# A change to a kernel

A Trainium2 kernel in raw Bass. Each change is traced through the code before it is run; then its result is given, and at the end why.

## The inputs

From the reference program:

~~~python
D_MODEL = 1024
BATCH = 1
SEQ = 256
DEPTH = 2
DN_ALPHA = (2.0 * DEPTH) ** 0.25
DN_BETA = (8.0 * DEPTH) ** -0.25
LN_EPS = 1e-5
NEG_INF = -1e30
D_FF = 256 * ((8 * D_MODEL // 3 + 255) // 256)
MACARON_WEIGHT = 0.5
CONV_CH = D_MODEL
CONV_WIDTH = 31
SSM_D_INNER = D_MODEL
SSM_HEAD_DIM = 64
SSM_HEADS = SSM_D_INNER // SSM_HEAD_DIM
SSM_GROUPS = 4
SSM_HEADS_PER_GROUP = SSM_HEADS // SSM_GROUPS
SSM_STATE = 128
SSM_CONV_WIDTH = 4
SSM_CHUNK = 256
SSM_CONV_DIM = SSM_D_INNER + 2 * SSM_GROUPS * SSM_STATE
NSA_HEAD_DIM = 64
NSA_HEADS = D_MODEL // NSA_HEAD_DIM
NSA_KV_HEADS = 4
NSA_GQA = NSA_HEADS // NSA_KV_HEADS
CMP_LEN = 32
CMP_STRIDE = 16
CMP_HIDDEN = 2 * NSA_HEAD_DIM
SEL_BLOCK = 64
N_SELECT = 16
WINDOW = 512
Q_BLOCK = 64
FORCED_SCORE = 1e4
ROPE_THETA = 10000.0
N_BRANCH = 3
A_IN = 2 * CONV_CH
B_IN = 2 * SSM_D_INNER + 2 * SSM_GROUPS * SSM_STATE + SSM_HEADS
C_IN = NSA_HEADS * NSA_HEAD_DIM + 6 * NSA_KV_HEADS * NSA_HEAD_DIM + 3 * NSA_HEADS
def setup_inputs(seed=0):
    out = dict(first_inputs(seed))
    for name, value in second_inputs(seed + 1).items():
        if name != "x":
            out[name + "_2"] = value
    return out
def setup_inputs(seed=0):
    import zlib
    import numpy as np
    out = dict(_drawn_inputs(seed))
    spreads = {}
    factors = {'ada_b': 8.0,
     'conv_a_b': 8.0,
     'norm_a_g': 8.0,
     'norm_a_b': 8.0,
     'ssm_conv_b': 8.0,
     'ssm_a_log': 2.668,
     'ssm_d': 6.433,
     'ssm_norm_w': 8.0,
     'cmp_pe_k': 8.0,
     'cmp_pe_v': 8.0,
     'cmp_k_w1': 8.0,
     'cmp_k_w2': 8.0,
     'cmp_v_w1': 4.925,
     'cmp_v_w2': 4.173,
     'norm_mix_2': 3.054,
     'att_q_norm_2': 8.0,
     'att_k_norm_2': 8.0,
     'att_sinks_2': 61.792,
     'm_head_norm_2': 7.019}
    for name, (base, spread) in spreads.items():
        noise = np.random.default_rng([zlib.crc32(name.encode()), seed]).standard_normal(out[name].shape)
        drawn = base * np.exp(spread * noise) if base else spread * noise
        out[name] = __import__('jax').numpy.asarray(drawn.astype(out[name].dtype))
    for name, factor in factors.items():
        out[name] = (out[name] * factor).astype(out[name].dtype)
    return out
~~~

## The kernel

This version passes the check below. Parts that the changes do not touch are left out, as marked.

~~~python
from contextlib import ExitStack
import numpy as np
import concourse.bass as bass
from concourse import mybir
F32 = mybir.dt.float32
F32R = mybir.dt.float32r
BF16 = mybir.dt.bfloat16
ALU = mybir.AluOpType
ACT = mybir.ActivationFunctionType
AX = mybir.AxisListType.X
P = 128
S = 256
D = 1024
ND = D // P
DEPTH = 2
RING = 9
HIGH = 3
FF = 2816
NF = FF // P
FF2 = 4096
NF2 = FF2 // P
TAPS_A, TAPS_B = 31, 4
NXB = 16
# ... lines 24 to 27 left out
C_MIX = C_FFN0 + 3 * NF
C_GLU = C_MIX
C_XBC = C_GLU + 16
C_Z = C_XBC + 16
C_SMALL = C_Z + 8
C_Q = C_SMALL + 1
# ... lines 34 to 36 left out
C_KW = C_KS + 2
C_VS = C_KW + 2
C_VW = C_VS + 2
C_GA = C_VW + 2
C_CK = C_GA + 8
C_CV = C_CK + 2
C_PA = C_CV + 2
C_SSM = C_PA + 4
C_ATT = C_SSM + 12
C_PC = C_ATT + 16
C_WO = C_PC + 8
C_FFN1 = C_WO + 8
N1 = C_FFN1 + 3 * NF
# ... lines 50 to 62 left out
def mix1(i):
    if i < C_CK:
        return i - C_MIX
    if i < C_ATT:
        return C_CK - C_MIX + [gate_b(n) for n in range(8)].index(i)
    return C_CK - C_MIX + 8 + (i - C_ATT) // 2
# ... lines 69 to 74 stand in the diff
    for name, n in parts:
        out[name] = at
        at += n
    out["all"] = at
    return out
PAR1 = offsets([("ada_b", 72), ("ln_g", 24), ("ln_b", 24), ("aw", ND * TAPS_A), ("ab", 8), ("ag", 8), ("abb", 8),
                ("xw", NXB * TAPS_B), ("xb", NXB), ("nw", 8), ("dsk", 8), ("dtb", 1), ("alog", 1),
# ... lines 82 to 88 left out
def constants():
# ... lines 90 to 110 left out
    for par in range(2):
        for m in range(P):
            dup[par, par * 64 + m % 64, m] = 1.0
# ... lines 114 to 116 left out
    half = 32
    inv = (10000.0 ** (-np.arange(half, dtype=f) / f(half))).astype(f)
# ... lines 119 to 151 left out
class Stream:
# ... lines 153 to 158 left out
    def uses(self, slot):
        return (self.n - slot + RING - 1) // RING
    def landed_value(self, l, i, rounds=0):
        return 16 * (self.landed_before(i % RING) + l * self.uses(i % RING) + i // RING + 1 + rounds)
    def done_value(self, l, i, rounds=0):
        return self.done_before() + l * self.n + i + 1 + RING + rounds * RING
# ... lines 165 to 171 stand in the diff
    dtt=1, dttc=1, acs=1, acsc=1, xt=4, xdt=4, cb=4, cbm=4, bc=16, ee=16, arg=16, mm=16, yh=16, ysil=8, bnorm=8,
    cs=2, cmx=2, cex=2, cp=2, ct=2, ptc=2, sc=16, nmx=16, ex=16, pr=16, tr=16, ptt=16, oc=4)
SIGNALS2 = dict(
    layer_done=1, par=16, usq=16, uvar=2, usd=2, copied=11, hsq=4, hvar=9, hsd=9, qn=5, rotp=5, rope=5, dup=1,
    dupc=1, fexp=1, mt=1, rt=1, mtc=1, qk=4, qkm=4, bc=4, me=4, arg=4, ee=4, mm=4, num=4, absd=4, hh=4, hm=4,
    sc=4, nmx=4, ex=4, pr=4, tr=4, ptt=4, pv=4, oc=2, gcopy=8, outsg=1, outm=8, relu=NF2, hid=NF2, hidhi=NF2, hidlo=NF2, xres=8,
    umod=16, uhi=16, ulo=16, hi=2 * NF2 + MIX2, lo=NF2, lo_g=NF2 + MIX2, aside=16, back=16)
class Buffers:
    pass
def memory(nc, ctx):
# ... lines 182 to 193 left out
    m.h, m.uhi = tiles(h[:], ND), tiles(hparts[:], ND)
    u, ulo = typed_twice("u", ND * S)
    m.u, m.ulo = tiles(u[:], ND), tiles(ulo[:], ND)
    eb = sb("eb", 2048)
    pt, ptr = typed_twice("pt", 4096)
    ap_ = sb("ap", ND * (S + TAPS_A - 1))
    ac, acr = typed_twice("ac", ND * S)
    xp = sb("xp", NXB * (S + TAPS_B - 1))
    xc = sb("xc", NXB * S)
# ... lines 203 to 216 left out
    m.par = sb("par", PAR1["all"])
# ... lines 218 to 224 left out
    m.ada = [buf[:, k * 1024:(k + 1) * 1024] for buf, n in ((xc, 4), (z, 2), (qr, 2)) for k in range(n)]
# ... lines 226 to 231 left out
    m.apad = tiles(ap_[:], ND)
    m.merged = tiles(ap_[:, 0:ND * S], ND)
    m.ac = tiles(ac[:], ND)
    m.oT = m.ac
    m.xpad = tiles(xp[:], NXB)
    m.xdt = xp[:, 0:2048].rearrange("p (a f) -> p a f", a=2)
    m.yb = tiles(xp[:, 2048:4096], ND)
    m.xc = tiles(xc[:], NXB)
    m.pcmp = xc[:, 0:1024].rearrange("p (a h n) -> p a h n", a=2, h=16)
    m.ptc = xc[:, 1024:2048].rearrange("p (g t) -> p g t", g=4)
# ... lines 242 to 268 left out
    m.gate_b = tiles(xc[:, 2048:4096], ND)
# ... lines 270 to 273 left out
    m.sd, m.rs = st[:, 0:256], st[:, 256:512]
# ... lines 275 to 278 left out
    m.qk_raw = [ac[:, i * 256:(i + 1) * 256] for i in range(5)]
# ... lines 280 to 287 left out
    m.vm = xc[:, 0:1024].rearrange("p (a f) -> p a f", a=2)
    m.om = tiles(xc[:, 1024:2048], 4)
# ... lines 290 to 293 left out
    m.qkm = xc[:, 2048:2816].rearrange("p (b t) -> p b t", b=2)
    m.em = xc[:, 2816:3328].rearrange("p (b t) -> p b t", b=2)
    m.den = xc[:, 3328:3840].rearrange("p (b t) -> p b t", b=2)
# ... lines 297 to 300 left out
    at = (i % RING) * 1024 + k * P
    return m.ring[:, at + a:at + b]
def high_of(m, i):
    return m.high[:, (i % HIGH) * 1024:(i % HIGH + 1) * 1024]
def low_of(m, i):
    return m.low[:, (i % RING) * 1024:(i % RING + 1) * 1024]
def chunk_of(m, i):
    return m.ring[:, (i % RING) * 1024:(i % RING + 1) * 1024]
def product3(mm, out, m, i, k, xh, xl, start, stop, cols=(0, P), **kw):
    a, b = k * P + cols[0], k * P + cols[1]
    hi, lo = high_of(m, i)[:, a:b], low_of(m, i)[:, a:b]
    mm(out, hi, xh, start=start, stop=False, **kw)
    mm(out, hi, xl, start=False, stop=False, **kw)
    return mm(out, lo, xh, start=False, stop=stop, **kw)
def product3_tokens(mm, out, m, i, k, xh, xl, start, stop, cols=(0, P)):
    a, b = k * P + cols[0], k * P + cols[1]
    hi, lo = high_of(m, i)[:, a:b], low_of(m, i)[:, a:b]
    mm(out, xh, hi, start=start, stop=False)
    mm(out, xl, hi, start=False, stop=False)
    return mm(out, xh, lo, start=False, stop=stop)
def two(ps, bank, a=0, n=256):
    return ps[:, bank, a:a + 2 * n].rearrange("p (n t) -> p n t", n=2)
def stream_weights(sp, m, source, stream):
    def load(l, i, rounds=0):
        src = source[bass.ds(l * stream.n + i + rounds * RING, 1)].rearrange("a p n -> (a p) n")
        at = (i % RING) * 1024
        sp.dma_start(m.ring[:, at:at + 1024], src).then_inc(stream.landed[i % RING], 16)
# ... lines 328 to 346 left out
def tensor1(nc, t, m, sem, stream, ada):
    ps, con = m.ps, m.con_of
    landed, done = stream.landed, stream.done
    mm = nc.tensor.matmul
    def layer(l):
        at = lambda name, k: l * SIGNALS1[name] + k
# ... lines 353 to 360 stand in the diff
                last = product3(mm, out, m, i, k, m.uhi[:, k], m.ulo[:, k], start=k == 0, stop=k == ND - 1)
            return last
        def accumulate_ones(bank, src, signal, k0, ones):
            for n in range(ND):
                t.wait_ge(sem[signal], at(signal, k0 + n + 1))
                last = mm(ps[:, bank, 0:S], ones, src[:, n], start=n == 0, stop=n == ND - 1)
            return last
        def layer_norm(at, src, sq, mu_bank, var_bank, resid_k):
            accumulate_ones(mu_bank, src, resid_k[0], resid_k[1], con("mean")).then_inc(sem["mu"], 1)
# ... lines 370 to 372 left out
        def ffn(q, cb, per):
# ... lines 374 to 377 left out
            def up(i, f, fk, rounds=0):
                for c in range(2):
                    t.wait_ge(sem["lo"], at("lo", 2 * NF * q + 2 * fk + c + 1))
                    for k in range(ND):
                        if f == 0 and c == 0:
                            t.wait_ge(sem["ulo"], at("ulo", 16 * q + k + 1))
                        last = product3(mm, ps[:, 4 + f % 3, c * S:(c + 1) * S], m, i + c, k, m.uhi_ffn[:, k], m.ulo[:, k],
# ... lines 385 to 391 stand in the diff
                                 m.hidlo[:, f % 3], start=False, stop=last, skip_group_check=True)
                x.then_inc(done, 1)
            up(cb, 0, 0)
            with t.Fori(0, 18 // per) as it:
                for j in range(per):
                    up(cb + 2 + 3 * j, 1 + j, per * it + 1 + j)
# ... lines 398 to 400 left out
            for f in range(19, NF):
# ... lines 402 to 408 left out
        for n in range(8):
            if n >= 4:
                t.wait_ge(sem["glu"], at("glu", n - 3))
            project(C_GLU + 2 * n, ps[:, unit(j), 0:S]).then_inc(done, 1)
            project(C_GLU + 2 * n + 1, ps[:, unit(j), S:2 * S]).then_inc(done, 1)
            j += 1
        for n in range(12):
            if n < 4:
                t.wait_ge(sem["glu"], at("glu", n + 5))
            else:
                t.wait_ge(sem["copied"], at("copied", n - 3))
            project(C_XBC + 2 * n, ps[:, unit(j), 0:S]).then_inc(done, 1)
# ... lines 421 to 427 stand in the diff
                                m.ulo[:, k, a * P:(a + 1) * P], start=k == 0, stop=k == ND - 1, cols=(0, 48))
        for k in range(ND):
            last = product3(mm, ps[0:16, unit(j), S:2 * S], m, C_SMALL, k, m.uhi[:, k], m.ulo[:, k],
                            start=k == 0, stop=k == ND - 1, cols=(64, 80))
        last.then_inc(done, 1)
        j += 1
        for n in range(8):
            t.wait_ge(sem["copied"], at("copied", 10 + n))
            project(C_Q + 2 * n, ps[:, unit(j), 0:S]).then_inc(done, 1)
            project(C_Q + 2 * n + 1, ps[:, unit(j), S:2 * S]).then_inc(done, 1)
            j += 1
        accumulate_ones(0, m.ac, "aconv", 0, con("mean")).then_inc(sem["mu"], 1)
        for b in range(2):
# ... lines 441 to 447 stand in the diff
                                               m.uhi[:, k, a * P:(a + 1) * P], m.ulo[:, k, a * P:(a + 1) * P],
                                               start=k == 0, stop=k == ND - 1)
                last.then_inc(done, 1)
            j += 1
            if b == 0:
                rms(1, m.sq_a, 1)
        for n in range(4):
            t.wait_ge(sem["copied"], at("copied", 20 + n))
# ... lines 456 to 459 left out
        for n in range(8):
            if n >= 2:
                t.wait_ge(sem["gcopy"], at("gcopy", n - 1))
            project(C_GA + n, ps[:, 2 + n % 2, 0:S]).then_inc(done, 1)
        def out_product(i, out, src):
            t.wait_ge(landed[i % RING], landed_at(i))
            for k in range(ND):
                last = mm(out, chunk_tile(m, i, k), src[:, k], start=k == 0, stop=k == 7)
            last.then_inc(done, 1)
        def project_a(n):
# ... lines 470 to 472 left out
            out_product(C_PA + n, ps[:, n, 0:S], m.ac)
        for b in range(2):
            for g in range(4):
                t.wait_ge(sem["rope"], at("rope", 4 * b + g + 1))
                src = m.kraw[:, b, g // 2]
                mm(ps[:, unit(j), 0:S], c1("dup", P, (g % 2) * P), src, start=True, stop=True)
                mm(ps[:, unit(j), S:2 * S], c1("rdup", P, (g % 2) * P), src, start=True, stop=True)\
# ... lines 480 to 482 left out
        for b in range(2):
            t.wait_ge(sem["kpe"], at("kpe", b + 1))
            for c in range(2):
                i = C_CK + 2 * b + c
# ... lines 487 to 495 left out
        mm(ps[:, unit(j), 0:60], m.par[:, PAR1["w2k"]:PAR1["w2k"] + P], m.gk, start=True, stop=True)\
# ... lines 497 to 505 left out
        for g in range(4):
            last = mm(ps[:, unit(j), g * 64:(g + 1) * 64], m.gr[:, g].rearrange("p r n -> p (r n)"),
                      m.par[:, PAR1["w2v"]:PAR1["w2v"] + 64], start=True, stop=True)
# ... lines 509 to 530 left out
        for h in range(4):
# ... lines 532 to 540 left out
            for n in range(4):
                f = 4 * (h % 2) + n
                last = nc.tensor.transpose(ps[:, unit(j), n * P:(n + 1) * P],
                                           m.xc[:, f, (h // 2) * P:(h // 2 + 1) * P], con("ident"))
# ... lines 545 to 555 left out
        for g in range(4):
# ... lines 557 to 560 left out
            B, C = m.xc[:, 8 + g], m.xc[:, 12 + g]
# ... lines 562 to 564 left out
            for r in range(4):
# ... lines 566 to 581 left out
                if r == 1:
# ... lines 583 to 586 left out
                    project(gate_b(2 * g), ps[:, unit(j), 0:S]).then_inc(done, 1)
                    j += 1
                elif r == 2:
                    t.wait_ge(sem["arg"], at("arg", 4 * g + 1))
                    out_product(C_SSM + 3 * g + 1, ps[:, unit(j), 0:S], m.ac)
                    j += 1
                elif r == 3:
                    t.wait_ge(sem["gcopy"], at("gcopy", 9 + 2 * g))
                    project(gate_b(2 * g + 1), ps[:, unit(j), 0:S]).then_inc(done, 1)
# ... lines 596 to 599 left out
        for a in range(2):
# ... lines 601 to 606 left out
            for h in range(16):
                lo = 64 * (h % 2)
                o = (h // 2) * 16
                last = mm(ps[:, unit(j + h % 2), o:o + CMP], m.qr[lo:lo + 64, h // 2, a * P:(a + 1) * P],
                          kcmp[lo:lo + 64, h // 4], start=True, stop=True)
# ... lines 612 to 623 left out
        def scores(i):
# ... lines 625 to 628 left out
            for r in range(4):
                h = 4 * g + r
                lo = 64 * (h % 2)
                last = mm(score_view(ps, i, a)[:, place_of(r)], m.qr[lo:lo + 64, h // 2, a * P:(a + 1) * P],
                          m.kr[lo:lo + 64, b, g, 0:kl], start=True, stop=True)
# ... lines 634 to 644 left out
        def values(i2):
# ... lines 646 to 653 left out
            for b in range(2):
                for k in range(a + 1):
                    for par in range(2):
                        last = mm(o[64 * par:64 * par + 64, :, a * P:(a + 1) * P],
                                  m.vt[:, b, k, g * 64:(g + 1) * 64],
                                  m.ptt[:, (2 * i2 + b) % 4, k, 2 * par:2 * par + 2], start=False, stop=a == 1 and b == 1 and k == 1,
# ... lines 660 to 664 left out
        for i in range(16):
# ... lines 666 to 670 left out
            if i % 2 == 0:
                if i >= 2:
                    t.wait_ge(sem["outm"], at("outm", 8 + i // 2))
                project(C_ATT + i, ps[:, 1, 0:S]).then_inc(done, 1)
            else:
# ... lines 676 to 678 left out
                out_product(C_ATT + i, ps[:, 1, 0:S], m.yb)
# ... lines 680 to 710 left out
def scalar1(nc, a, m, sem, stream, par_source, aside):
# ... lines 712 to 714 left out
    def layer(l):
        at = lambda name, k: l * SIGNALS1[name] + k
        landed_at = lambda i, rounds=0: stream.landed_value(l, i, rounds)
        done_at = lambda i, rounds=0: stream.done_value(l, i, rounds)
        par = lambda name, at=0, n=1: m.par[:, PAR1[name] + at:PAR1[name] + at + n]
        gate = lambda i, n: m.mod[:, (3 * i + 2) * 8 + n:(3 * i + 2) * 8 + n + 1]
        bank = lambda j: 4 + j % 4
        a.wait_ge(sem["layer_done"], at("layer_done", 1))
        a.dma_start(m.par[:], par_source[bass.ds(l, 1)].rearrange("a p n -> (a p) n")).then_inc(sem["par"], 16)
        def high(i, rounds=0):
            act(high_of(m, i), chunk_of(m, i), ACT.Copy).then_inc(sem["hi"], 1)
# ... lines 726 to 729 left out
        def high_u(i, dst):
            for n in range(ND):
                a.wait_ge(sem["umod"], at("umod", 8 * i + n + 1))
                act(dst[:, n], m.u[:, n], ACT.Copy).then_inc(sem["uhi"], 1)
# ... lines 734 to 737 left out
        def ffn(q, cb, per):
# ... lines 739 to 742 left out
            def hidden_high(f, fk):
                a.wait_ge(sem["hid"], at("hid", q * NF + fk + 1))
                act(m.hidhi[:, f % 3], m.hid[:, f % 3], ACT.Copy).then_inc(sem["hidhi"], 1)
            def step(i, f, fk, rounds=0):
                silu(i, f, rounds)
                later_high(i + 3, rounds)
                hidden_high(f, fk)
# ... lines 750 to 767 left out
        def squares(k, src, dst, signal, k0, var_bank):
            for n in range(ND):
                a.wait_ge(sem[signal], at(signal, k0 + n + 1))
                act(dst[:, n], src[:, n], ACT.Square).then_inc(sem["sq"], 1)
# ... lines 772 to 775 left out
        first_highs(C_MIX)
# ... lines 777 to 780 left out
        high_u(1, m.uhi)
        j = 0
        for n in range(8):
            later_high(C_GLU + 2 * n + 3)
            a.wait_ge(done, done_at(C_GLU + 2 * n + 1))
# ... lines 786 to 788 left out
            later_high(C_GLU + 2 * n + 4)
            j += 1
        copied = sem["copied"]
        for n in range(8):
            later_high(C_XBC + 2 * n + 3)
            a.wait_ge(done, done_at(C_XBC + 2 * n + 1))
            act(m.xpad[:, 2 * n:2 * n + 2, TAPS_B - 1:], two(ps, bank(j)), ACT.Copy).then_inc(copied, 1)
            later_high(C_XBC + 2 * n + 4)
            j += 1
        for n in range(4):
            later_high(C_Z + 2 * n + 3)
            a.wait_ge(done, done_at(C_Z + 2 * n + 1))
            act(m.z[:, 2 * n:2 * n + 2], two(ps, bank(j)), ACT.Silu).then_inc(copied, 1)
            later_high(C_Z + 2 * n + 4)
            j += 1
        a.wait_ge(done, done_at(C_SMALL))
        act(m.gates, two(ps, bank(j), 0, 48), ACT.Sigmoid)
        act(m.dtraw, ps[0:16, bank(j), S:2 * S], ACT.Identity, bias=par("dtb")[0:16]).then_inc(copied, 1)
        later_high(C_SMALL + 3)
        j += 1
        for n in range(4):
            later_high(C_Q + 2 * n + 3)
            a.wait_ge(done, done_at(C_Q + 2 * n + 1))
            act(m.qr[:, 2 * n:2 * n + 2], two(ps, bank(j)), ACT.Copy, scale=0.125).then_inc(copied, 1)
            later_high(C_Q + 2 * n + 4)
            j += 1
        for b, dst in enumerate((m.kc, m.vc)):
            later_high(C_KC + 2 * b + 3)
            a.wait_ge(done, done_at(C_KC + 2 * b + 1))
            for par_ in range(2):
                for nxt in range(2):
                    last = act(dst[64 * nxt:64 * nxt + 64, par_::2, 0:S - nxt],
                               two(ps[64 * par_:64 * par_ + 64], bank(j))[:, :, nxt:S], ACT.Copy)
            last.then_inc(copied, 1)
            later_high(C_KC + 2 * b + 4)
            j += 1
        for b in range(2):
            later_high(C_KS + 2 * b + 3)
            a.wait_ge(done, done_at(C_KS + 2 * b + 1))
            act(m.kraw[:, b], two(ps, bank(j)), ACT.Copy).then_inc(copied, 1)
            later_high(C_KS + 2 * b + 4)
            j += 1
        for n in range(ND):
            a.wait_ge(sem["cent"], at("cent", 8 + n + 1))
            act(m.sq_a[:, n], m.ac[:, n], ACT.Square).then_inc(sem["sq"], 1)
        for b in range(2):
            later_high(C_VS + 2 * b + 3)
            a.wait_ge(done, done_at(C_VS + 2 * b + 1))
            act(m.vt[:, b], two(ps, bank(j)), ACT.Copy).then_inc(copied, 1)
            later_high(C_VS + 2 * b + 4)
# ... lines 839 to 842 left out
        for n in range(ND):
            a.wait_ge(sem["anrs"], at("anrs", n + 1))
            act(m.ac[:, n], m.ac[:, n], ACT.Silu, scale=par("ag", n), bias=par("abb", n)).then_inc(sem["anorm"], 1)
        for n in range(NXB):
            if n % 2 == 0:
                a.wait_ge(done, done_at(C_GA + n // 2))
                act(m.gate_a[:, n // 2], ps[:, 2 + n // 2 % 2, 0:S], ACT.Copy).then_inc(sem["gcopy"], 1)
                if n // 2 + 3 < 8:
                    later_high(C_GA + n // 2 + 3)
            a.wait_ge(sem["xconv"], at("xconv", n + 1))
            act(m.xc[:, n], m.xc[:, n], ACT.Silu).then_inc(sem["xsilu"], 1)
# ... lines 854 to 865 left out
        act(m.aexp[0:16], par("alog")[0:16], ACT.Exp)
# ... lines 867 to 870 left out
        for n in range(2):
            later_high(gate_b(n))
# ... lines 873 to 877 left out
        for h in range(16):
            a.wait_ge(sem["arg"], at("arg", h + 1))
            act(m.ee[:, h % 2], m.ee[:, h % 2], ACT.Exp).then_inc(sem["ee"], 1)
            if h % 2 == 1:
                a.wait_ge(done, done_at(gate_b(h // 2)))
                act(m.gate_b_raw[h // 2], ps[:, bank(j + 8 * (h // 4) + (3, 7)[h % 4 // 2]), 0:S], ACT.Copy)\
                    .then_inc(sem["gcopy"], 1)
                if h // 2 < 7:
                    later_high(gate_b(h // 2) + 3)
# ... lines 887 to 889 left out
        for n in range(8):
            last = act(m.gate_b[:, n], m.gate_b_raw[n], ACT.Sigmoid)
# ... lines 892 to 920 left out
        for i in range(16):
# ... lines 922 to 926 left out
            if i % 2 == 0:
                a.wait_ge(done, done_at(C_ATT + i))
                act(m.gate_c[:, i // 2], ps[:, 1, 0:S], ACT.Copy).then_inc(sem["gcopy"], 1)
                if i < 14:
                    later_high(C_ATT + 2 + i)
# ... lines 932 to 965 left out
def vector1(nc, v, m, sem, stream, ada):
    ps, con = m.ps, m.con_of
    landed, done = stream.landed, stream.done
    tt, ts, stt = nc.vector.tensor_tensor, nc.vector.tensor_scalar, nc.vector.scalar_tensor_tensor
    def layer(l):
        at = lambda name, k: l * SIGNALS1[name] + k
        landed_at = lambda i, rounds=0: stream.landed_value(l, i, rounds)
        done_at = lambda i, rounds=0: stream.done_value(l, i, rounds)
        par = lambda name, at=0, n=1: m.par[:, PAR1[name] + at:PAR1[name] + at + n]
        c1 = lambda name, n=P, at=0: m.conb[:, CON1[name] + at:CON1[name] + at + n]
        bank = lambda j: 4 + j % 4
        HIGHS = 3 * NF + MIX1
        def low(i, count):
            v.wait_ge(sem["hi"], at("hi", count))
            tt(low_of(m, i), chunk_of(m, i), high_of(m, i), ALU.subtract).then_inc(sem["lo"], 1)
# ... lines 981 to 985 left out
        v.wait_ge(sem["par"], at("par", 16))
        tt(m.mod[:, 0:24], m.raw[:, 24:48], par("ada_b", 0, 24), ALU.add)
# ... lines 988 to 990 left out
        def modulate(i):
            for n in range(ND):
                last = ts(m.u[:, n], m.h[:, n], m.sc1[:, 8 * i + n:8 * i + n + 1],
                          m.mod[:, 24 * i + n:24 * i + n + 1], ALU.mult, ALU.add)
                last.then_inc(sem["umod"], 1)
        def low_u(i, uhi):
            for n in range(ND):
                v.wait_ge(sem["uhi"], at("uhi", 8 * i + n + 1))
                tt(m.ulo[:, n], m.u[:, n], uhi[:, n], ALU.subtract).then_inc(sem["ulo"], 1)
# ... lines 1000 to 1003 left out
        def centre(k, src, bank_, k0):
            v.wait_ge(sem["mu"], at("mu", k + 1))
            for n in range(ND):
                tt(src[:, n], src[:, n], ps[:, bank_, 0:S], ALU.subtract).then_inc(sem["cent"], 1)
        def inverse_root(k):
            v.wait_ge(sem["sd"], at("sd", k + 1))
            nc.vector.reciprocal(m.rs, m.sd)
            v.drain()
        def norm(i, at, bank_):
            centre(at[0], m.h, bank_, 0)
            if i == 1:
                first_lows(1, C_FFN1)
            inverse_root(at[1])
            for n in range(ND):
                tt(m.h[:, n], m.h[:, n], m.rs, ALU.mult)
            v.drain()
            for n in range(ND):
                last = ts(m.h[:, n], m.h[:, n], par("ln_g", 8 * i + n), par("ln_b", 8 * i + n), ALU.mult, ALU.add)
# ... lines 1022 to 1026 left out
        def ffn(q, cb, per):
            low_u(2 * q, m.uhi_ffn)
            def hidden(f, fk):
                v.wait_ge(sem["silu"], at("silu", q * NF + fk + 1))
                tt(m.hid[:, f % 3], ps[:, 4 + f % 3, S:2 * S], m.silu[:, f % 3], ALU.mult)\
                    .then_inc(sem["hid"], 1)
            def hidden_low(f, fk):
                v.wait_ge(sem["hidhi"], at("hidhi", q * NF + fk + 1))
                tt(m.hidlo[:, f % 3], m.hid[:, f % 3], m.hidhi[:, f % 3], ALU.subtract)\
# ... lines 1036 to 1041 left out
            with v.Fori(0, 18 // per) as it:
                g = ada.group(l, q, it)
                for j in range(per):
                    i, f, fk = cb + 3 + 3 * j, 1 + j, per * it + 1 + j
                    hidden(f, fk)
                    low(i + 3, HIGHS * q + 3 * fk + 4)
                    hidden_low(f, fk)
# ... lines 1049 to 1051 left out
                    low(i + 5, HIGHS * q + 3 * fk + 6)
# ... lines 1053 to 1066 left out
        tt(m.mod[:, 24:72], m.raw[:], par("ada_b", 24, 48), ALU.add)
        v.drain()
        scale_and_gate(1)
        scale_and_gate(2)
        norm(0, (0, 0), 4)
        v.nop().then_inc(sem["normed"], 1)
        modulate(1)
# ... lines 1074 to 1086 stand in the diff
                        ts(dst[:, n], src[:, n, 0:S], par(w, n * taps), par(b, n), ALU.mult, ALU.add)
                    else:
# ... lines 1089 to 1112 stand in the diff
        cos, sin = c1("cos", S), c1("sin", S)
        for n in range(4):
            v.wait_ge(sem["rotp"], at("rotp", n + 1))
            q, tmp = m.qr[:, 2 * n:2 * n + 2], m.sg[:, 2 * (n % 2):2 * (n % 2) + 2]
            tt(tmp, two(ps, bank(j)), both(sin), ALU.mult)
            tt(q, q, both(cos), ALU.mult)
# ... lines 1119 to 1153 left out
        def add_branch(branch, n, y, chunk):
            g = (m.gate_b, m.gate_c)[branch - 1][:, n]
# ... lines 1156 to 1201 left out
        for n in range(ND):
            v.wait_ge(sem["yh"], at("yh", 4 * (n // 2) + 4))
            stt(m.yb[:, n], m.xc[:, n], par("dsk", n), ps[:, n // 2, (n % 2) * S:(n % 2 + 1) * S], ALU.mult, ALU.add)
# ... lines 1205 to 1207 left out
        inverse_root(2)
        for n in range(ND):
            stt(m.yb[:, n], m.yb[:, n], par("nw", n), m.rs, ALU.mult, ALU.mult).then_inc(sem["bnorm"], 1)
# ... lines 1211 to 1213 left out
        for a in range(2):
# ... lines 1215 to 1222 left out
            tt(p, p, wide(m.cst[:, 0, a], 16, CMP), ALU.subtract).then_inc(sem["cmx"], 1)
# ... lines 1224 to 1262 left out
        for i in range(16):
# ... lines 1264 to 1266 left out
            if i % 2 == 1:
                add_branch(1, i // 2, ps[:, 1, 0:S], C_ATT + i)
# ... lines 1269 to 1277 left out
        v.nop().then_inc(sem["layer_done"], 1)
# ... lines 1279 to 1284 left out
def gpsimd1(nc, g, m, sem, stream, ada, ada_source):
# ... lines 1286 to 1297 left out
    def layer(l):
        at = lambda name, k: l * SIGNALS1[name] + k
        def low_down(i, q, fk):
            g.wait_ge(sem["hi"], at("hi", (3 * NF + MIX1) * q + i_of(fk)))
            nc.gpsimd.tensor_tensor(low_of(m, i), chunk_of(m, i), high_of(m, i), ALU.subtract)\
                .then_inc(sem["lo_g"], 1)
        i_of = lambda fk: 3 * fk + 5
        def ffn(q, cb, per):
            each = 8 // (2 * per // 3)
            g.wait_ge(sem["umod"], at("umod", 16 * q + 1))
# ... lines 1308 to 1315 left out
                            load_later(ada.group(l, q, it + 1), k)
            with g.Fori(0, 18 // per - 1) as it:
                steps(it, True)
            steps(18 // per - 1, False)
            for f in range(19, 21):
                low_down(cb + 3 * f + 4, q, f)
            g.wait_ge(sem["hi"], at("hi", (3 * NF + MIX1) * q + 3 * NF))
# ... lines 1323 to 1329 stand in the diff
                .then_inc(sem["lo_g"], 1)
        ffn(1, C_FFN1, 6)
    with g.Fori(0, DEPTH) as l:
        layer(l)
def log1p(nc, v, y, z, z2, out, p):
    tt, ts, stt = nc.vector.tensor_tensor, nc.vector.tensor_scalar, nc.vector.scalar_tensor_tensor
# ... lines 1336 to 1352 left out
def tensor2(nc, t, m, sem, stream):
# ... lines 1354 to 1356 left out
    def layer(l):
        at = lambda name, k: l * SIGNALS2[name] + k
# ... lines 1359 to 1362 left out
        def project(i, out, cols=(0, P)):
            t.wait_ge(sem["lo_g"], at("lo_g", i + 1))
            for k in range(ND):
                if i == E_Q:
                    t.wait_ge(sem["ulo"], at("ulo", k + 1))
                last = product3(mm, out, m, i, k, m.uhi[:, k], m.ulo[:, k], start=k == 0, stop=k == ND - 1, cols=cols)
            return last
        def token_major(i, bank, width, col):
            t.wait_ge(sem["lo_g"], at("lo_g", i + 1))
            for a in range(2):
                for k in range(ND):
                    last = product3_tokens(mm, ps[:, bank, a * width + col:a * width + col + P], m, i, k,
                                           m.uhi[:, k, a * P:(a + 1) * P], m.ulo[:, k, a * P:(a + 1) * P],
# ... lines 1376 to 1394 left out
        t.wait_ge(sem["copied"], at("copied", 1))
# ... lines 1396 to 1398 left out
        t.wait_ge(sem["copied"], at("copied", 2))
        j = pair(E_QM, j)
        t.wait_ge(sem["copied"], at("copied", 3))
        j = pair(E_KM, j)
        for q in range(2):
            t.wait_ge(sem["copied"], at("copied", 4 + q))
# ... lines 1405 to 1407 left out
        t.wait_ge(sem["copied"], at("copied", 6))
        j = pair(E_OM, j)
        t.wait_ge(sem["copied"], at("copied", 7))
# ... lines 1411 to 1417 left out
        for n in range(5):
            if n < 4:
                t.wait_ge(sem["copied"], at("copied", 8 + n))
# ... lines 1421 to 1445 left out
        def scores(i):
# ... lines 1447 to 1449 left out
            for r in range(4):
                lo = 64 * (r % 2)
                last = mm(score_view(ps, i, a)[:, place_of(r)], m.qa[lo:lo + 64, 2 * g + r // 2, a * P:(a + 1) * P],
                          m.ka[lo:lo + 64, g, 0:P * (a + 1)], start=True, stop=True)
# ... lines 1454 to 1495 left out
        for h in range(4):
            lo = 64 * (h % 2)
            if h >= 2:
                t.wait_ge(sem["qkm"], at("qkm", h - 1))
            q, k = m.qm[lo:lo + 64, h // 2], m.km[lo:lo + 64, h // 2]
# ... lines 1501 to 1519 left out
        for b, src in enumerate((m.att, m.hm)):
            for q in range(4):
# ... lines 1522 to 1530 left out
                for c in range(2):
                    for k in range(4):
                        last = mm(ps[:, unit(j), c * S:(c + 1) * S], chunk_tile(m, i, 4 * c + k), src[:, k],
# ... lines 1534 to 1550 left out
        def up(i, f, fk):
            t.wait_ge(sem["lo"], at("lo", fk + 1))
            for k in range(ND):
                if f == 0:
                    t.wait_ge(sem["ulo"], at("ulo", 8 + k + 1))
                last = product3(mm, ps[:, 4 + f % 3, 0:S], m, i, k, m.uhi_ffn[:, k], m.ulo[:, k],
                                start=k == 0, stop=k == ND - 1)
            last.then_inc(done, 1)
        def down(i, f, fk, last=False):
            t.wait_ge(sem["lo_g"], at("lo_g", MIX2 + fk + 1))
            t.wait_ge(sem["hidlo"], at("hidlo", fk + 1))
# ... lines 1562 to 1576 left out
def scalar2(nc, a, m, sem, stream, par_source, aside):
# ... lines 1578 to 1580 left out
    def layer(l):
        at = lambda name, k: l * SIGNALS2[name] + k
        landed_at = lambda i, rounds=0: stream.landed_value(l, i, rounds)
        done_at = lambda i, rounds=0: stream.done_value(l, i, rounds)
        par = lambda name, at=0, n=1: m.par[:, PAR2[name] + at:PAR2[name] + at + n]
        bank = lambda j: 4 + j % 4
        a.wait_ge(sem["layer_done"], at("layer_done", 1))
        a.dma_start(m.par[:, 0:PAR2["all"]], par_source[bass.ds(l, 1)].rearrange("a p n -> (a p) n"))\
            .then_inc(sem["par"], 16)
        a.dma_start(aside, m.h).then_inc(sem["aside"], 16)
        def high(i):
            act(high_of(m, i), chunk_of(m, i), ACT.Copy).then_inc(sem["hi"], 1)
# ... lines 1593 to 1603 left out
        def high_u(i, dst):
            for n in range(ND):
                a.wait_ge(sem["umod"], at("umod", 8 * i + n + 1))
                act(dst[:, n], m.u[:, n], ACT.Copy).then_inc(sem["uhi"], 1)
# ... lines 1608 to 1612 left out
        high_u(0, m.uhi)
        copied = sem["copied"]
        a.wait_ge(sem["par"], at("par", 16))
        j = 0
        for n in range(3):
# ... lines 1618 to 1623 left out
            last.then_inc(copied, 1)
# ... lines 1625 to 1627 left out
        act(m.va, two(ps, bank(j), 0, P), ACT.Copy).then_inc(copied, 1)
# ... lines 1629 to 1631 left out
        act(m.ow[:, 0], ps[0:4, bank(j), 0:S], ACT.Identity, bias=par("ib")[0:4])
        act(m.ow[:, 1], ps[0:4, bank(j), S:2 * S], ACT.Identity, bias=par("fb")[0:4]).then_inc(copied, 1)
        later_high(E_IF + 3)
        j += 1
        for i, dst in ((E_QM, m.qm), (E_KM, m.km)):
            later_high(i + 3)
            a.wait_ge(done, done_at(i + 1))
            act(dst, two(ps, bank(j)), ACT.Copy).then_inc(copied, 1)
            later_high(i + 4)
            j += 1
        for q in range(2):
            later_high(E_VM + 2 * q + 3)
            a.wait_ge(done, done_at(E_VM + 2 * q + 1))
            act(m.vm[:, :, q * S:(q + 1) * S], two(ps, bank(j)), ACT.Copy).then_inc(copied, 1)
            later_high(E_VM + 2 * q + 4)
            j += 1
        for q in range(2):
            later_high(E_OM + 2 * q + 3)
            a.wait_ge(done, done_at(E_OM + 2 * q + 1))
            act(m.om[:, 2 * q:2 * q + 2], two(ps, bank(j)), ACT.Sigmoid).then_inc(copied, 1)
# ... lines 1652 to 1731 left out
        def hidden_high(f, fk):
            a.wait_ge(sem["hid"], at("hid", fk + 1))
            act(m.hidhi[:, f % 3], m.hid[:, f % 3], ACT.Copy).then_inc(sem["hidhi"], 1)
        def step(i, f, fk, rounds=0):
            relu(i, f, rounds)
            later_high(i + 3, rounds)
            hidden_high(f, fk)
# ... lines 1739 to 1751 left out
def vector2(nc, v, m, sem, stream):
    ps, con = m.ps, m.con_of
    landed, done = stream.landed, stream.done
    tt, ts, stt = nc.vector.tensor_tensor, nc.vector.tensor_scalar, nc.vector.scalar_tensor_tensor
    def layer(l):
        at = lambda name, k: l * SIGNALS2[name] + k
        landed_at = lambda i, rounds=0: stream.landed_value(l, i, rounds)
        done_at = lambda i, rounds=0: stream.done_value(l, i, rounds)
        par = lambda name, at=0, n=1: m.par[:, PAR2[name] + at:PAR2[name] + at + n]
        c2 = lambda name, n=P, at=0: m.conb[:, CON2[name] + at:CON2[name] + at + n]
        bank = lambda j: 4 + j % 4
        def rms(k, gain):
            v.wait_ge(sem["par"], at("par", 16))
            v.wait_ge(sem["usd"], at("usd", k + 1))
            nc.vector.reciprocal(m.rs, m.sd)
            v.drain()
            for n in range(ND):
                last = stt(m.u[:, n], m.h[:, n], par(gain, n), m.rs, ALU.mult, ALU.mult)
                last.then_inc(sem["umod"], 1)
        def low_u(i, uhi):
            for n in range(ND):
                v.wait_ge(sem["uhi"], at("uhi", 8 * i + n + 1))
                tt(m.ulo[:, n], m.u[:, n], uhi[:, n], ALU.subtract).then_inc(sem["ulo"], 1)
        rms(0, "nmix")
        low_u(0, m.uhi)
        for n in range(5):
# ... lines 1778 to 1780 left out
            stt(m.qk_raw[n], m.qk_raw[n], par("qn" if n < 4 else "kn"), m.hsq[n], ALU.mult, ALU.mult)\
                .then_inc(sem["qn"], 1)
        v.drain()
        for n in range(5):
            b = bank(16 + n)
            dst = m.qa[:, n] if n < 4 else m.kda
            v.wait_ge(sem["rotp"], at("rotp", n + 1))
            tt(m.tmp[n % 2], ps[:, b, 0:S], c2("sinq" if n < 4 else "sink", S), ALU.mult)
            tt(dst, m.qk_raw[n], c2("cosq" if n < 4 else "cosk", S), ALU.mult)
            v.drain()
            tt(dst, dst, m.tmp[n % 2], ALU.add).then_inc(sem["rope"], 1)
# ... lines 1792 to 1796 left out
        tt(w(1), w(1), w(5), ALU.subtract)
# ... lines 1798 to 1806 left out
        tt(w(6), w(5), w(2), ALU.subtract).then_inc(sem["mt"], 1)
# ... lines 1808 to 1899 left out
        def low(i, count):
            v.wait_ge(sem["hi"], at("hi", MIX2 + count))
            tt(low_of(m, i), chunk_of(m, i), high_of(m, i), ALU.subtract).then_inc(sem["lo"], 1)
# ... lines 1903 to 1906 left out
        def hidden(f, fk):
            v.wait_ge(sem["relu"], at("relu", fk + 1))
            tt(m.hid[:, f % 3], m.silu[:, f % 3], m.silu[:, f % 3], ALU.mult).then_inc(sem["hid"], 1)
        def hidden_low(f, fk):
            v.wait_ge(sem["hidhi"], at("hidhi", fk + 1))
# ... lines 1912 to 1928 left out
        v.nop().then_inc(sem["layer_done"], 1)
    with v.Fori(0, DEPTH) as l:
        layer(l)
def gpsimd2(nc, g, m, sem):
    def layer(l):
        at = lambda name, k: l * SIGNALS2[name] + k
        def low_down(i, count):
            g.wait_ge(sem["hi"], at("hi", MIX2 + count))
            nc.gpsimd.tensor_tensor(low_of(m, i), chunk_of(m, i), high_of(m, i), ALU.subtract)\
                .then_inc(sem["lo_g"], 1)
        for i in range(MIX2):
            g.wait_ge(sem["hi"], at("hi", i + 1))
            nc.gpsimd.tensor_tensor(low_of(m, i), chunk_of(m, i), high_of(m, i), ALU.subtract)\
                .then_inc(sem["lo_g"], 1)
# ... lines 1943 to 1951 left out
def build(nc, x, c, con, con1, con2, stream1, ada_w, stream2, par1, par2, aside, out):
    with ExitStack() as ctx:
        m = memory(nc, ctx)
        sem = lambda name: ctx.enter_context(nc.semaphore(name))
# ... lines 1956 to 1963 left out
        def _(sp):
# ... lines 1965 to 1971 left out
            sp.wait_ge(sem2["layer_done"], 1 + DEPTH)
# ... lines 1973 to 1991 left out
        def _(v):
# ... lines 1993 to 1998 left out
            v.nop().then_inc(sem1["layer_done"], 1)
# ... lines 2000 to 2003 left out
            v.nop().then_inc(sem2["layer_done"], 1)
# ... lines 2005 to 2065 left out
        for name, src in (("pek", "cmp_pe_k"), ("pev", "cmp_pe_v")):
# ... lines 2067 to 2109 left out
def kernel(**inputs):
# ... lines 2111 to 2125 left out
    aside = nc.dram_tensor("h_aside", (P, ND, S), F32, kind="Internal").ap()
# ... lines 2127 to 2129 left out
~~~

## The check

Each version is built for the chip and then run in the instruction-level simulator with its race detector on. The run must end, and the outputs must be finite and agree with the reference within bounds. A version can fail by a data race, a semaphore race, a deadlock, NaN or inf, wrong values, a read of memory that it has not written, or a refusal by the build. The simulator fills memory that was never written with NaN and refuses most reads of bytes that still belong to an earlier tile.

## Change 1, to the kernel above

~~~diff
--- before.py
+++ after.py
@@ -69,6 +69,7 @@
 def gate_b(n):
     return C_SSM + 3 * (n // 2) + 2 * (n % 2)
 MIX1 = C_CK - C_MIX + 16
+PROJ1 = C_CK - C_MIX
 MIX2 = E_BR
 def offsets(parts):
     at, out = 0, {}
@@ -165,7 +166,7 @@
     def last(self, slot):
         return self.n - 1 - (self.n - 1 - slot) % RING
 SIGNALS1 = dict(
-    layer_done=1, par=16, umod=24, uhi=24, ulo=24, hi=6 * NF + MIX1, lo=4 * NF, lo_g=2 * NF + MIX1,
+    layer_done=1, par=16, umod=24, uhi=24, ulo=24, hi=6 * NF + MIX1, lo=4 * NF, lo_m=PROJ1, lo_g=2 * NF + 16,
     normed=1, aside=16, back=16, silu=2 * NF, hid=2 * NF, hidhi=2 * NF, hidlo=2 * NF, scaled=24, resid=24, mu=4, cent=32,
     sq=40, var=5, sd=5, sg=8, glu=8, copied=23, aconv=8, xconv=16, xsilu=16, kpe=2, rotp=12, rope=12,
     gelu=1, kc1=1, kcr=1, kc2=1, kcmp=1, vb=1, vbc=1, anrs=8, anorm=8, pv=8, outsg=3, gcopy=24, outm=24, dtexp=1, dtv=1,
@@ -353,8 +354,13 @@
         landed_at = lambda i, rounds=0: stream.landed_value(l, i, rounds)
         done_at = lambda i, rounds=0: stream.done_value(l, i, rounds)
         c1 = lambda name, n=P, at=0: m.conb[:, CON1[name] + at:CON1[name] + at + n]
+        def low_made(i):
+            if i < C_CK:
+                t.wait_ge(sem["lo_m"], at("lo_m", i - C_MIX + 1))
+            else:
+                t.wait_ge(sem["lo_g"], at("lo_g", NF + mix1(i) - PROJ1 + 1))
         def project(i, out):
-            t.wait_ge(sem["lo_g"], at("lo_g", NF + mix1(i) + 1))
+            low_made(i)
             for k in range(ND):
                 if i == C_MIX:
                     t.wait_ge(sem["ulo"], at("ulo", 8 + k + 1))
@@ -385,7 +391,7 @@
                                         start=k == 0, stop=k == ND - 1)
                     last.then_inc(done, 1)
             def down(i, f, fk, rounds=0, last=False):
-                t.wait_ge(sem["lo_g"], at("lo_g", q * (NF + MIX1) + fk + 1))
+                t.wait_ge(sem["lo_g"], at("lo_g", q * (NF + 16) + fk + 1))
                 t.wait_ge(sem["hidlo"], at("hidlo", q * NF + fk + 1))
                 for n in range(ND):
                     x = product3(mm, ps[:, n // 2, (n % 2) * S:(n % 2 + 1) * S], m, i, n, m.hidhi[:, f % 3],
@@ -421,7 +427,7 @@
             project(C_XBC + 2 * n + 1, ps[:, unit(j), S:2 * S]).then_inc(done, 1)
             j += 1
         t.wait_ge(sem["copied"], at("copied", 9))
-        t.wait_ge(sem["lo_g"], at("lo_g", NF + mix1(C_SMALL) + 1))
+        low_made(C_SMALL)
         for a in range(2):
             for k in range(ND):
                 product3_tokens(mm, ps[:, unit(j), a * 48:a * 48 + 48], m, C_SMALL, k, m.uhi[:, k, a * P:(a + 1) * P],
@@ -441,7 +447,7 @@
             t.wait_ge(sem["copied"], at("copied", 18 + b))
             for c in range(2):
                 i = C_VS + 2 * b + c
-                t.wait_ge(sem["lo_g"], at("lo_g", NF + mix1(i) + 1))
+                low_made(i)
                 for a in range(2):
                     for k in range(ND):
                         last = product3_tokens(mm, ps[:, unit(j), a * S + c * P:a * S + (c + 1) * P], m, i, k,
@@ -1074,13 +1080,20 @@
         nc.vector.memset(m.apad[:, :, 0:TAPS_A - 1], 0.0)
         nc.vector.memset(m.xpad[:, :, 0:TAPS_B - 1], 0.0)
         low_u(1, m.uhi)
+        def low_mix(i):
+            v.wait_ge(sem["hi"], at("hi", 3 * NF + i - C_MIX + 1))
+            tt(low_of(m, i), chunk_of(m, i), high_of(m, i), ALU.subtract).then_inc(sem["lo_m"], 1)
         def glu(n):
             v.wait_ge(sem["sg"], at("sg", n + 1))
             tt(m.apad[:, n, TAPS_A - 1:], ps[:, bank(n), 0:S], m.sg[:, n % 4], ALU.mult).then_inc(sem["glu"], 1)
+        for i in range(C_GLU, C_GLU + 3):
+            low_mix(i)
         for n in range(4):
+            low_mix(C_GLU + 2 * n + 3)
             glu(n)
+            low_mix(C_GLU + 2 * n + 4)
         v.drain()
-        def conv(dst, src, w, b, taps, lo, hi, signal, between=()):
+        def conv(dst, src, w, b, taps, lo, hi, signal, between=(), lows=()):
             for k in range(taps):
                 for n in range(lo, hi):
                     if k == 0:
@@ -1089,24 +1102,33 @@
                         last = stt(dst[:, n], src[:, n, k:k + S], par(w, n * taps + k), dst[:, n], ALU.mult, ALU.add)
                         if k == taps - 1:
                             last.then_inc(sem[signal], 1)
+                if k < len(lows):
+                    low_mix(lows[k])
                 if k in between:
                     glu(hi + between.index(k))
                 v.drain()
-        conv(m.ac, m.apad, "aw", "ab", TAPS_A, 0, 4, "aconv", between=(3, 7, 11, 15))
-        conv(m.ac, m.apad, "aw", "ab", TAPS_A, 4, ND, "aconv")
-        for q in range(2):
-            v.wait_ge(sem["copied"], at("copied", 4 * q + 4))
-            conv(m.xc, m.xpad, "xw", "xb", TAPS_B, 8 * q, 8 * q + 8, "xconv")
+        half = C_GLU + 11 + TAPS_A
+        conv(m.ac, m.apad, "aw", "ab", TAPS_A, 0, 4, "aconv", between=(3, 5, 7, 9), lows=range(C_GLU + 11, half))
+        conv(m.ac, m.apad, "aw", "ab", TAPS_A, 4, ND, "aconv", lows=range(half, C_VS))
+        for i in range(C_VS, C_VS + 2):
+            low_mix(i)
+        centre(1, m.ac, 0, 8)
+        for i in range(C_VS + 2, C_GA):
+            low_mix(i)
+        v.wait_ge(sem["copied"], at("copied", 4))
+        conv(m.xc, m.xpad, "xw", "xb", TAPS_B, 0, 8, "xconv", lows=range(C_GA, C_GA + 3))
+        inverse_root(1)
+        for n in range(ND):
+            tt(m.ac[:, n], m.ac[:, n], m.rs, ALU.mult).then_inc(sem["anrs"], 1)
+        v.wait_ge(sem["copied"], at("copied", 8))
+        conv(m.xc, m.xpad, "xw", "xb", TAPS_B, 8, NXB, "xconv", lows=range(C_GA + 3, C_GA + 7))
+        low_mix(C_GA + 7)
         for b, (src, pe) in enumerate(((m.kc, "pek"), (m.vc, "pev"))):
             v.wait_ge(sem["copied"], at("copied", 18 + b))
             for q in range(16):
                 last = ts(m.kp[b][:, q].rearrange("p (g n) -> p g n", g=4), src[:, :, 2 * q:2 * q + 225:16],
                           par(pe, q), None, ALU.add)
             last.then_inc(sem["kpe"], 1)
-        centre(1, m.ac, 0, 8)
-        inverse_root(1)
-        for n in range(ND):
-            tt(m.ac[:, n], m.ac[:, n], m.rs, ALU.mult).then_inc(sem["anrs"], 1)
         j = 31
         def both(t, n=2, k=S):
             return t.rearrange("p (a t) -> p a t", a=1).to_broadcast([P, n, k])
@@ -1323,7 +1345,7 @@
             nc.gpsimd.tensor_tensor(low_of(m, cb + 65), chunk_of(m, cb + 65), high_of(m, cb + 65),
                                     ALU.subtract).then_inc(sem["lo_g"], 1)
         ffn(0, C_FFN0, 3)
-        split = [*range(C_MIX, C_CK), *(gate_b(n) for n in range(8)), *range(C_ATT, C_ATT + 16, 2)]
+        split = [*(gate_b(n) for n in range(8)), *range(C_ATT, C_ATT + 16, 2)]
         for i in split:
             g.wait_ge(sem["hi"], at("hi", 3 * NF + mix1(i) + 1))
             nc.gpsimd.tensor_tensor(low_of(m, i), chunk_of(m, i), high_of(m, i), ALU.subtract)\
~~~

### Trace

1. Hunks in order.
   - PROJ1 = C_CK - C_MIX is added.
   - SIGNALS1 gains lo_m = PROJ1, and lo_g becomes 2*NF + 16.
   - tensor1 gains `low_made`, and `project` calls it.
   - `down` counts lo_g with q*(NF+16).
   - C_SMALL and the C_VS products wait through `low_made`.
   - vector1 gains `low_mix`, lows inside glu and conv, an earlier `centre`/`inverse_root`/anrs, and kpe placed last.
   - gpsimd's `split` loses range(C_MIX, C_CK).

2. Offsets from C_MIX: GLU 0, XBC 16, Z 32, SMALL 40, Q 41. From `C_KW = C_KS + 2` on, the layout with 16 chunks following C_Q fits KC 49, VC 51, KS 53, KW 55, VS 57, VW 59, GA 61, CK 69. The loop `for n in range(8): project(C_Q + 2 * n` covers 41 to 56, and the VS loop covers 57 to 60. So PROJ1 = 69 and MIX1 = 85.

3. Does Vector make the lows in index order, as a single counter needs?
   - The first loop gives 0, 1, 2. The glu trips n=0..3 give 3,4 / 5,6 / 7,8 / 9,10.
   - half = 42. The first conv has 31 taps and makes 11..41. The second makes 42..56, 15 items in 31 taps.
   - Then come 57, 58, centre, 59, 60. The xc convs have 4 taps and make 61..63, then 64..67. Last is 68.
   - That is 3+8+31+15+2+2+3+4+1 = 69, equal to lo_m, each in order. `t.wait_ge(sem["lo_m"], at("lo_m", i - C_MIX + 1))` therefore names the right increment, from one engine only.

4. lo_g per layer is now NF from ffn 0, 16 from split and NF from ffn 1. gate_b(0) has mix1 = 69, so its wait is NF+1. C_ATT+14 has mix1 = 84, so its wait is NF+16. `down` with q=1 starts at NF+17. The total 2*NF+16 agrees. The hi counts are unchanged: `low_mix` waits 3*NF + i - C_MIX + 1, which is gpsimd's old value for i < C_CK.

5. Can Vector wait for a hi that needs Vector's own later work? The body of `later_high` (734-737) is left out. With HIGH = 3 its slot is free only after done of i-3, so that dependence is assumed.
   - Trip n=0: low 3 needs hi 3, hence done 0, hence low 0 (made). glu(0) needs sg 1, hence done 1. low 4 needs done 1, after the sigmoid.
   - n=3: low 9 needs done 6. glu(3) needs done 7 with low 7 made. low 10 needs done 7.

6. First conv, where glu(4..7) moved to taps 3, 5, 7, 9.
   - k=0: low 11 needs done 8. Tensor n=4 waits glu 1, which is met.
   - k=2: low 13 needs done 10 (glu 2). k=3: low 14 needs done 11, then glu(4).
   - k=4: low 15 needs done 12 (glu 3). k=5: low 16, then glu(5).
   - k=6: low 17 needs done 14. Tensor n=7 waits glu 4, met before the conv. k=7: low 18, then glu(6).
   - k=8: low 19 needs done 16. XBC n=0 waits glu 5, met at k=3. k=9: low 20, then glu(7) with sg 8.
   - k=10: low 21 needs done 18, which waits glu 6 (met at k=5). k=12: low 23 needs done 20, glu 7 (met at k=7). k=14: low 25 needs done 22, glu 8 (met at k=9).
   - From there tensor waits only `copied`, which Scalar supplies. k=30: low 41 needs done 38 with low 38 made.
   The old taps 3, 7, 11, 15 would have put glu(7) behind low 25, which needs done 22 and so glu 8; the new ones leave slack at every trip.

7. Second conv: low 56 at k=14 needs done 53. Tensor reaches 53 at n=6 of the Q loop, before `accumulate_ones(0, m.ac, "aconv", ...)`, which waits aconv 8 from tap 30. No cycle forms. Lows 57 and 58 need done 54 and 55, also in that loop.

8. Around `centre`: it waits mu 2, which follows aconv 8, and tensor needs no low between. low 59 needs hi 59, issued in the KS loop after done 56. low 60 needs hi 60, issued after Scalar's squares, which wait cent; `centre` has already given those, and done 57 has low 57. Placing centre between 58 and 59 is what lets 60 proceed.

9. xc convs. hi 61 needs done 58, hi 62 done 59, hi 63 done 60, and lows 58..60 exist. Tensor's `rms(1, ...)` between them waits squares, which are finished. Then sd 2 arrives and anrs follows. Scalar's GA trips: n=0 gives hi 64 before waiting xconv 1. n=2, 4, 6, 8 give hi 65..68 after at most xconv 8, which the first xc conv has signalled. hi 67 needs done 64, with low 64 made at tap 0; hi 68 needs done 65. Tensor's GA waits on gcopy are fed by the same Scalar trips. The chain advances to 68.

10. Are slots reused safely? high i+3 and chunk i+9 are rewritten only after done i, and done i follows lo_m i, so Vector's reads precede. low slot i%9 was last read by product i-9, earlier on Tensor than the done behind hi i; the Trainium skill states MATMULs complete in program order. Old gpsimd writes to those slots were consumed behind lo_g. gate_b lows later overwrite Vector lows behind hi in the same way.

11. Vector neighbours. The skill warns that same-engine read-after-write is not safe without a wait. Each conv tap still ends in `v.drain()`, the new low before it touching only its own slot. `centre` follows the second conv's drain. The ac multiply by rs follows the drain inside `inverse_root`, long after centre. glu(7) at k=9 is drained before the second conv reads apad 4..7. xc writes do not touch ac or rs.

12. Operands: `low_mix` uses the same tensor_tensor subtract on the same views as Vector's existing `low`, all in SBUF, so it is legal. One more semaphore joins the roughly 150 named or implied ones.

13. xpad reads: the first xc conv uses tiles 0..7 after copied 4, the second tiles 8..15 after copied 8. Both counts equal the removed `4 * q + 4`. Scalar's Silu works on tiles already signalled by xconv.

14. Order lost: anrs used to follow the second xc conv and kpe, so Scalar's Silu on ac and its gate_a copies came after Vector's reads of kc and vc. Now gate_a can be written before kpe reads them. Does gate_a share bytes with kc, vc or xpad? The printed views put xdt and yb on xpad, not gate_a. The lines placing gate_a, kc, vc and kp are left out, so no fault can be shown here. kp itself is read by the CK products after GA in both orders.

15. PSUM: centre reads bank 0 before anrs, and C_PA uses `m.ac` after anorm, hence later. The GA banks 2 and 3 keep their gcopy waits. The glu banks keep the glu waits. No new bank overlap appears.

16. Weighing: the counts close exactly, and the tap-by-tap chain of lows, glu, done and hi has no cycle. The riskiest place is low 60 after centre, closed by cent arriving first. The one open point is the aliasing of gate_a in unseen lines. The forecast is a pass.

Verdict before the run: it passes the check (chance of passing: 80 in 100).

### Result

The version passed the check. It also gave the right result on a Trainium2 chip.

## Why change 1 passed

A near version deadlocked:

~~~text
DeadlockException: Deadlock detected!
simulate(): machine quiescent with 24 timeline(s) still parked — deadlock:
  Core 0: DVE waits for ACT, ACT waits for DVE.
  The program has branches, so an instruction said to be still to come may never run.
  Core 0: DVE is stuck at I-12118 (TensorTensor, kernel.py:1085): a_hi (Sem105) is 126 and must be >= 127. ACT I-8501 (Activation, kernel.py:731) adds 1 on each pass of its loop, and ACT is stuck in that loop at I-9258; 135 more instructions would add to it.
  Core 0: ACT is stuck at I-9258 (Activation, kernel.py:839): a_cent (Sem119) is 8 and must be >= 9. DVE I-11515 (TensorTensor, kernel.py:1013) adds 1 on each pass of its 
~~~

From that version to this one:

~~~diff
--- before.py
+++ after.py
@@ -1110,8 +1110,18 @@
         half = C_GLU + 11 + TAPS_A
         conv(m.ac, m.apad, "aw", "ab", TAPS_A, 0, 4, "aconv", between=(3, 5, 7, 9), lows=range(C_GLU + 11, half))
-        conv(m.ac, m.apad, "aw", "ab", TAPS_A, 4, ND, "aconv", lows=range(half, C_CK))
-        for q in range(2):
-            v.wait_ge(sem["copied"], at("copied", 4 * q + 4))
-            conv(m.xc, m.xpad, "xw", "xb", TAPS_B, 8 * q, 8 * q + 8, "xconv")
+        conv(m.ac, m.apad, "aw", "ab", TAPS_A, 4, ND, "aconv", lows=range(half, C_VS))
+        for i in range(C_VS, C_VS + 2):
+            low_mix(i)
+        centre(1, m.ac, 0, 8)
+        for i in range(C_VS + 2, C_GA):
+            low_mix(i)
+        v.wait_ge(sem["copied"], at("copied", 4))
+        conv(m.xc, m.xpad, "xw", "xb", TAPS_B, 0, 8, "xconv", lows=range(C_GA, C_GA + 3))
+        inverse_root(1)
+        for n in range(ND):
+            tt(m.ac[:, n], m.ac[:, n], m.rs, ALU.mult).then_inc(sem["anrs"], 1)
+        v.wait_ge(sem["copied"], at("copied", 8))
+        conv(m.xc, m.xpad, "xw", "xb", TAPS_B, 8, NXB, "xconv", lows=range(C_GA + 3, C_GA + 7))
+        low_mix(C_GA + 7)
         for b, (src, pe) in enumerate(((m.kc, "pek"), (m.vc, "pev"))):
             v.wait_ge(sem["copied"], at("copied", 18 + b))
@@ -1120,8 +1130,4 @@
                           par(pe, q), None, ALU.add)
             last.then_inc(sem["kpe"], 1)
-        centre(1, m.ac, 0, 8)
-        inverse_root(1)
-        for n in range(ND):
-            tt(m.ac[:, n], m.ac[:, n], m.rs, ALU.mult).then_inc(sem["anrs"], 1)
         j = 31
         def both(t, n=2, k=S):
~~~

The delicate place is low 60, which is C_VW + 1, the last chunk of the loop over `C_VS + 2 * b + c` (C_VS is 57 counted from C_MIX). Scalar issues its high half by `later_high(C_VS + 2 * b + 3)` at b = 0, which follows the loop of squares with `a.wait_ge(sem["cent"], at("cent", 8 + n + 1))`. Vector must therefore run `centre(1, m.ac, 0, 8)` before low 60. The passing code makes lows 57 and 58, centres, then makes 59 and 60.

The near version put `lows=range(half, C_CK)` into the second conv and left `centre` after the xc convs and kpe. half is 42, so low 60 fell on tap 18. The message fits in layer 0: a_hi must be 3·22 + 60 + 1 = 127 and stands at 126, highs 0 to 59 of the mix being issued, while Scalar waits for a_cent 9, the first increment of that `centre`.

A second cycle of this kind is avoided by placing anrs before the second xc conv: that conv's low 64 needs a high issued after Scalar's Silu on ac, which waits anrs (not run). The deciding rule comes from the code: each engine runs its stream in order, so a producer must not sit behind a wait that depends on it. The message confirms it.

The trace in hindsight. The forecast was right. Step 8 decided it: hi 60 comes after the squares, the squares wait `cent`, and centre stands before low 60. The near run parks exactly there. Step 9 closed the matching chain through anrs and hi 64 to 68. Steps 5 and 10 rested on the left-out body of `later_high`; the near message's 126 agrees with the assumed order of highs. Step 12's semaphore total was an estimate, and the build accepted the kernel. Step 14 left the aliasing of gate_a with kc and vc open; the race detector found nothing in the passing run.

To carry over. When work moves to an engine that also produces what its supplier waits for, list the supplier's instructions in order and check, item by item, that nothing the moved wait needs lies behind a signal the new host sends later.
